# A change to a kernel

A Trainium2 kernel in raw Bass. Each change is traced through the code before it is run; then its result is given, and at the end why.

## The inputs

From the reference program:

~~~python
D_MODEL = 2048
BATCH = 1
SEQ = 256
DEPTH = 2
HEAD_DIM = 128
A_HEADS = 6
A_HALF = HEAD_DIM // 2
A_WIDTH = A_HEADS * HEAD_DIM
B_HEADS = 6
B_WIDTH = B_HEADS * HEAD_DIM
B_Q_RANK = 512
B_KV_RANK = 256
IDX_HEADS = 16
IDX_DIM = 64
TOPK_MAX = 256
C_GROUPS = 4
C_GROUP_DIM = 128
C_WIDTH = C_GROUPS * C_GROUP_DIM
CHUNK = 128
MIX_WIDTH = A_WIDTH + B_WIDTH + C_WIDTH
IN_SIZES = (A_WIDTH, A_WIDTH, A_WIDTH, B_Q_RANK, B_KV_RANK, IDX_DIM, IDX_HEADS, C_WIDTH, C_WIDTH)
IN_COLS = sum(IN_SIZES)
MEM_LEN = 256
X_HEADS = 4
X_DIM = 128
FFN_HIDDEN = ((-(-8 * D_MODEL // 3) + 255) // 256) * 256
REL_BUCKETS = 32
REL_MAX_DIST = 128
REL_HEADS = A_HEADS + B_HEADS
Q_BLOCK = 128
EPS = 1e-6
DEPTH_2 = 1
HEAD_DIM_2 = 64
N_Q_HEADS = D_MODEL // 128
N_KV_HEADS = 4
Q_PER_KV = N_Q_HEADS // N_KV_HEADS
ATTN_W = N_Q_HEADS * HEAD_DIM_2
KV_W = N_KV_HEADS * HEAD_DIM_2
WINDOW = 128
BLOCK = 128
SSM_W = D_MODEL // 2
GROUP = 16
N_GROUPS = SSM_W // GROUP
STATE = 64
NORM_EPS = 1e-6
def setup_inputs(seed=0):
    out = dict(first_inputs(seed))
    for name, value in second_inputs(seed + 1).items():
        if name != "x":
            out[name + "_2"] = value
    return out
def setup_inputs(seed=0):
    import zlib
    import numpy as np
    out = dict(_drawn_inputs(seed))
    spreads = {}
    factors = {'c_ln_g': 2.932,
     'c_ln_b': 6.368,
     'norm_w_2': 8.0,
     'q_norm_w_2': 8.0,
     'k_norm_w_2': 8.0,
     'sinks_2': 8.0,
     'A_re_2': 64.0,
     'A_im_2': 64.0,
     'log_dt_2': 64.0,
     'B_re_2': 64.0,
     'B_im_2': 64.0,
     'C_re_2': 64.0,
     'C_im_2': 64.0,
     'b_glu_2': 53.093}
    for name, (base, spread) in spreads.items():
        noise = np.random.default_rng([zlib.crc32(name.encode()), seed]).standard_normal(out[name].shape)
        drawn = base * np.exp(spread * noise) if base else spread * noise
        out[name] = __import__('jax').numpy.asarray(drawn.astype(out[name].dtype))
    for name, factor in factors.items():
        out[name] = (out[name] * factor).astype(out[name].dtype)
    return out
~~~

## The kernel

This version passes the check below. Parts that the changes do not touch are left out, as marked.

~~~python
import math
from contextlib import ExitStack
import concourse.bass as bass
import numpy as np
from concourse import mybir
F32 = mybir.dt.float32
F32R = mybir.dt.float32r
ALU = mybir.AluOpType
ACT = mybir.ActivationFunctionType
AX = mybir.AxisListType
P = 128
D = 2048
KD = D // P
T = 256
NT = T // P
L = 2
HA, HB, HX = 6, 6, 4
# ... lines 18 to 23 left out
KU = 2
W = 512
SLOTS = 4
# ... lines 27 to 30 left out
        self.name, self.kchunks, self.width, self.form = name, kchunks, width, form
        self.unit, self.index = unit, index
        self.ku = KU * W // width if name in PACKED else KU
        self.units = kchunks // self.ku
        self.parity, self.turn = index % 2, index // 2
        self.end = unit + self.units
        self.blocks = width // P
def plan(specs):
    groups, unit = {}, 0
    for n, (name, kchunks, width, form) in enumerate(specs):
# ... lines 41 to 59 left out
LG, LU = plan(LAYER)
# ... lines 61 to 73 left out
SG, SU = plan(SECOND)
# ... lines 75 to 79 left out
    units = [("unit", g, n) for g in groups for n in range(g.units)]
# ... lines 81 to 100 left out
    for tag, at, pitch, late in (("b", ends["uk1"] + 2, 2.7, (1, 2, 3, 4)),
                                 ("a", ends["va1"] - 2.4, 2, (1, 1.35, 2.35, 3.35))):
# ... lines 103 to 186 left out
    def __init__(self, layer, turn=None):
        self.layer, self.turn = layer, turn
    def n(self, kind, count):
        per, step, before = COUNTS[kind] if isinstance(kind, str) else (kind, 0, 0)
        if self.layer is None:
            return count
        value = self.layer * per + (before + count)
        return value if self.turn is None or not step else self.turn * step + value
# ... lines 195 to 213 left out
def build(nc, stream, x, mem, x_cols, mem_cols, params, rows, post_g, sparams, sinks, onehot, rel, b_rows, c_pack, out,
          toep_scratch, mem_scratch, turn_scratch, map_scratch, b_scratch, u_scratch):
    ctx = ExitStack()
    with ctx:
        place = [nc.sbuf_base + (-nc.sbuf_base) % 512]
        base = place[0]
        ctx.enter_context(nc.sbuf_tensor("arena", [P, (nc.sbuf_usable_end - base) // 4 - 16], F32))
# ... lines 221 to 228 left out
        hi = [sb(f"hi{s}", [P, KU, W], F32R) for s in range(SLOTS)]
        lo = [sb(f"lo{s}", [P, KU, W], F32R) for s in range(SLOTS)]
        h = sb("h", [P, NT, D])
        x_at = place[0]
        xh = sb("xh", [P, KD, T], F32R)
        xl = sb("xl", [P, KD, T], F32R)
# ... lines 235 to 245 left out
        ident = sb("ident", [P, P])
# ... lines 247 to 266 left out
        cq = sb("cq", [P, NT, W])
# ... lines 268 to 281 left out
        qxT = at_offset("qxT", r_at + 8192, [P, HX, T])
# ... lines 283 to 347 left out
        acc = [ctx.enter_context(nc.psum_tensor(f"acc{n}", [P, NT, W], F32)) for n in range(2)]
        tp = [ctx.enter_context(nc.psum_tensor(f"tp{n}", [P, 4, T], F32)) for n in range(2)]
        accC = [a[:, :, :].rearrange("p a (b t) -> p (a b) t", t=T) for a in acc]
        def sem(name):
            return ctx.enter_context(nc.semaphore(name))
        raw_loaded = [sem(f"raw_loaded{s}") for s in range(SLOTS)]
# ... lines 354 to 359 stand in the diff
        tp_read = [sem(f"tp_read{n}") for n in range(2)]
        const_ready = sem("const_ready")
        start_loaded = sem("start_loaded")
# ... lines 363 to 384 left out
        h_quads = sem("h_quads")
# ... lines 386 to 393 left out
        x_pair = sem("x_pair")
        x_half = sem("x_half")
# ... lines 396 to 412 left out
        x_split = sem("x_split")
# ... lines 414 to 474 left out
        pss, prs = small[:, 240:248].rearrange("p (t n) -> p t n", t=NT), small[:, 4:6]
# ... lines 476 to 505 left out
        def take_turn(pe, pos, turn):
            pe.wait_ge(tp_read[turn % 2], pos.n("turn2", turn // 2 + 1))
            return tp[turn % 2]
        def see_turn(eng, pos, turn):
            eng.wait_ge(tp_full, pos.n("turn", turn + 1))
            return tp[turn % 2]
        def after_turn(eng, pos, turn):
            eng.wait_ge(tp_read[turn % 2], pos.n("turn2", turn // 2 + 2))
        def see_group(eng, pos, g):
            eng.wait_ge(unit_used, pos.n("unit", g.end + SLOTS))
            return (accC if g.form == "C" else acc)[g.parity]
        def after_group(eng, pos, g):
            eng.wait_ge(acc_read[g.parity], pos.n("acc", g.turn + 2))
# ... lines 519 to 547 left out
        def _(sp):
# ... lines 549 to 552 left out
            for s in range(SLOTS):
                sp.wait_ge(split_done, s + 1)
                sp.dma_start(flat(raw[s]), stream[s * P:(s + 1) * P, :]).then_inc(raw_loaded[s], 16)
                load_mem(s + 1, max(2, 4 * s), 4 * s + 4)
            with sp.Fori(1, (MU + L * LU + SU) // SLOTS) as i:
                for s in range(SLOTS):
                    sp.wait_ge(split_done, i * SLOTS + (s + 1))
# ... lines 560 to 564 left out
            for t in range(NT):
                if t == 0:
                    sp.wait_ge(out_first, 1)
                else:
                    after_group(sp, Pos(L), SG["out3"])
                sp.dma_start(out[t * P:(t + 1) * P, 3 * W:4 * W], h[:, t, 3 * W:4 * W]).then_inc(out_stored, 16)
# ... lines 571 to 577 stand in the diff
                        pe.wait_ge(acc_read[g.parity], pos.n("acc", g.turn + 1))
                        if also_read is not None:
                            also_read()
                    if unit_ready is not None:
                        unit_ready(n)
                    if quad_ready is not None and n % 2 == 0:
                        quad_ready(n // 2)
                    s = (g.unit + n) % SLOTS
# ... lines 586 to 591 stand in the diff
                            for t in range(NT):
                                o = a[:, t, 0:g.width]
                                ah, al = a_h[:, c, t * P:(t + 1) * P], a_l[:, c, t * P:(t + 1) * P]
                                nc.tensor.matmul(o, ah, high, start=first, stop=False)
                                nc.tensor.matmul(o, ah, low, start=False, stop=False)
                                last = nc.tensor.matmul(o, al, high, start=False, stop=final)
                        else:
                            for b in range(g.blocks):
                                o = a[:, b, :]
                                wh, wl = hi[s][:, k, b * P:(b + 1) * P], lo[s][:, k, b * P:(b + 1) * P]
                                nc.tensor.matmul(o, wh, a_h[:, c, :], start=first and b % 2 == 0, stop=False,
                                                 skip_group_check=True)
                                nc.tensor.matmul(o, wh, a_l[:, c, :], start=False, stop=False, skip_group_check=True)
                                last = nc.tensor.matmul(o, wl, a_h[:, c, :], start=False, stop=final,
                                                        skip_group_check=True)
                    last.then_inc(unit_used, 1)
            def first_unit(pos, g, a_h, a_l):
                s = g.unit % SLOTS
                pe.wait_ge(acc_read[g.parity], pos.n("acc", g.turn + 1))
                pe.wait_ge(hi_done, g.unit + 1)
# ... lines 612 to 617 left out
                pe.wait_ge(split_done, g.unit + 1 + SLOTS)
# ... lines 619 to 622 left out
                last.then_inc(unit_used, 1)
            def last_product(pos, g, a_h, a_l, also_read=None):
# ... lines 625 to 628 left out
                for t in range(NT):
                    for n in range(early, g.units):
                        if n == 0 and t == 0:
                            pe.wait_ge(acc_read[g.parity], pos.n("acc", g.turn + 1))
# ... lines 633 to 635 left out
                        if t == 0:
                            pe.wait_ge(split_done, pos.n("unit", g.unit + n + 1 + SLOTS))
                        for k in range(KU):
                            c = n * KU + k
                            ah, al = a_h[:, c, t * P:(t + 1) * P], a_l[:, c, t * P:(t + 1) * P]
                            nc.tensor.matmul(a[:, t, :], ah, hi[s][:, k, :], start=c == 0, stop=False)
                            nc.tensor.matmul(a[:, t, :], ah, lo[s][:, k, :], start=False, stop=False)
                            last = nc.tensor.matmul(a[:, t, :], al, hi[s][:, k, :], start=False,
                                                    stop=c == g.kchunks - 1)
                        if t == NT - 1:
# ... lines 646 to 651 stand in the diff
                    last = nc.tensor.transpose(o[:, c, t * P:(t + 1) * P], src, ident[:, :])
                if ends:
                    last.then_inc(tp_full, 1)
            def norm(pos, k, tag, turns):
# ... lines 656 to 663 left out
                def quad_ready(q):
                    after_turn(pe, pos, turns[f"{tag}{q}"])
                    if q < 2:
                        transposes(pos, turns[f"{tag}{q + 2}"], part(q + 2, range(NT)))
                return quad_ready
# ... lines 669 to 675 stand in the diff
                def tile(o, q, t):
                    for c in range(4):
                        last = nc.tensor.transpose(o[:, c, t * P:(t + 1) * P],
                                                   h[:, t, (4 * q + c) * P:(4 * q + c + 1) * P], ident[:, :])
                    return last
                def quad(q):
                    o = take_turn(pe, pos, turns[f"{tag}{q}"])
                    for t in range(NT):
                        pe.wait_ge(h_quads, pos.n(24, 8 * k + 2 * q + t + 1))
                        last = tile(o, q, t)
                    last.then_inc(tp_full, 1)
                both = [take_turn(pe, pos, turns[f"{tag}{q}"]) for q in (0, 1)]
# ... lines 688 to 711 stand in the diff
                    if n % 2 == 0:
                        pe.wait_ge(x_half, pos.n(12, n // 2 + 1))
                    else:
                        after_turn(pe, pos, LTP[f"pre{n // 2}"])
                return unit_ready
# ... lines 717 to 723 stand in the diff
                                also_read=squared)
            pe.sem_inc(unit_used, SLOTS)
            pe.wait_ge(const_ready, 1)
            pos = Pos(None)
            def mem_ready(n):
                pe.wait_ge(mem_half, n + 1)
                if n == 2:
                    pe.wait_ge(start_loaded, 32)
                    pe.wait_ge(acc_read[1], 1)
# ... lines 733 to 747 left out
            for n in range(MG["mem_k1"].units):
                product(pos, MG["mem_k1"], xh, xl, only=n, quad_ready=lambda q: pe.wait_ge(mem_split, q + 1))
            product(pos, MG["mem_v1"], xh, xl)
            for layer in range(L):
                pos = Pos(layer)
                ready = raw_norm(pos, 0, "pre", LTP, LG["cq"]) if layer else given_rows(pos)
                for step, *at in MIX:
                    if step == "unit":
                        g, n = at
                        if g is LG["qi0"] and n == 0:
# ... lines 758 to 764 stand in the diff
                            product(pos, g, ckh, ckl, only=n)
                    elif step == "rsb":
                        pe.wait_ge(rs_spread, pos.n(1, 1))
# ... lines 768 to 776 left out
                    elif step == "ix":
# ... lines 778 to 787 left out
                        last.then_inc(tp_full, 1)
                    elif step == "bL":
# ... lines 790 to 795 left out
                        for hh in range(2):
                            hd = 2 * hp + hh
                            last = nc.tensor.matmul(o[:, hh, 0:P * (i + 1)], qbT[:, hd, i * P:(i + 1) * P],
                                                    kbT[:, hd, 0:P * (i + 1)], start=True, stop=True)
                        last.then_inc(tp_full, 1)
                    elif step == "aL":
# ... lines 802 to 812 left out
                        last.then_inc(tp_full, 1)
# ... lines 814 to 818 left out
                    elif step == "bV":
# ... lines 820 to 823 left out
                        for hh in range(2):
                            hd = 2 * hp + hh
# ... lines 826 to 829 left out
                        last.then_inc(tp_full, 1)
                    elif step == "aV":
# ... lines 832 to 838 left out
                        for hh in range(2):
                            hd = 2 * hp + hh
# ... lines 841 to 844 left out
                        last.then_inc(tp_full, 1)
# ... lines 846 to 851 left out
                    elif step == "c":
# ... lines 853 to 857 left out
                                w = PC["c_w"].start + g * P
                                last = nc.tensor.matmul(o[:, g, t * P:(t + 1) * P], cv[:, t, g * P:(g + 1) * P],
                                                        par[:, w:w + P], start=True, stop=True)
# ... lines 861 to 875 stand in the diff
                            last.then_inc(x_logits, 1)
                    last.then_inc(tp_full, 1)
                values = acc[LG["xq"].parity]
                for i in range(NT):
# ... lines 880 to 889 left out
                    last.then_inc(tp_full, 1)
                for i in range(NT):
                    for m in range(2):
                        pe.wait_ge(x_copied, pos.n(4, 2 * i + m + 1))
                        for hd in (2 * m, 2 * m + 1):
                            for b in range(NT):
# ... lines 896 to 903 stand in the diff
                    pe.wait_ge(gated, pos.n("gated", j + 1))
                    transposes(pos, LTP[f"h{j}"], [(c, t, hm[j % 2][:, t, c * P:(c + 1) * P])
                                                   for c in range(4) for t in range(NT)])
                def down(pos, j):
                    after_turn(pe, pos, LTP[f"h{j}"])
                    for n in range(4):
                        if n == 3 and j == NJ - 2:
                            across(pos, NJ - 1)
                        product(pos, LG[f"down{j}_{n}"], hTh, hTl)
                def hidden(pos, j):
                    product(pos, LG[f"gate{j}"], xh, xl)
# ... lines 915 to 921 stand in the diff
                        hidden(Pos(layer, turn), j)
                for j in (NJ - 2, NJ - 1):
                    hidden(pos, j)
                after_turn(pe, pos, LTP[f"h{NJ - 1}"])
                for n in range(3):
                    product(pos, LG[f"down{NJ - 1}_{n}"], h2h, h2l)
# ... lines 928 to 934 stand in the diff
                transposes(pos, STP[f"rsb{t}"], [(0, 0, rs_wide2[:, t, :])])
            product(pos, SG["kv"], xh, xl)
            for step, *at in SMIX:
                if step == "unit":
# ... lines 939 to 952 left out
                elif step == "wL":
# ... lines 954 to 964 left out
                    last.then_inc(tp_full, 1)
# ... lines 966 to 970 left out
                elif step == "wV":
# ... lines 972 to 982 left out
                    last.then_inc(tp_full, 1)
                elif step == "inputs":
# ... lines 985 to 991 left out
                    last.then_inc(tp_full, 1)
                elif step == "outputs":
# ... lines 994 to 1002 left out
                    last.then_inc(tp_full, 1)
            for n in range(2):
                product(pos, SG[f"glub{n}"], ysh, ysl,
                        quad_ready=None if n else lambda q: pe.wait_ge(ys_split, q + 1))
# ... lines 1007 to 1011 left out
            for n in range(4):
                product(pos, SG[f"sp{n}"], prh, prl,
                        quad_ready=None if n else lambda q: pe.wait_ge(glu_split, q + 1))
# ... lines 1015 to 1029 left out
            def ahead(self, pos, g, limit=LU + SLOTS):
                while self.next < min(g.end + self.LEAD, limit):
                    self.split(pos, self.next)
                    self.next += 1
# ... lines 1034 to 1040 left out
        def _(act):
            def split(pos, u):
                s = u % SLOTS
                act.wait_ge(raw_loaded[s], pos.n("raw", 16 * (u // SLOTS + 1)))
                act.wait_ge(unit_used, pos.n("unit", u + 1))
                w = width_of(pos, u)
                nc.scalar.activation(hi[s][:, :, 0:w], raw[s][:, :, 0:w], ACT.Copy).then_inc(hi_done, 1)
            units = Splitter(split)
            def copy_group(pos, g, out, func=ACT.Copy):
                units.ahead(pos, g)
                a = see_group(act, pos, g)
                a = a[:, 0:g.blocks, :] if g.form == "C" else a[:, :, 0:g.width]
                nc.scalar.activation(out, a, func).then_inc(acc_read[g.parity], 1)
            def scaled_group(pos, g, out, func=ACT.Copy):
# ... lines 1055 to 1058 left out
                last.then_inc(acc_read[g.parity], 1)
# ... lines 1060 to 1074 left out
            def norm(pos, k, tag, turns, gain, src, g):
                squares_in(pos, src, k)
                across_high(pos, tag, turns, gain, g)
            def raw_norm(pos, k, tag, turns, gain, g):
# ... lines 1079 to 1086 stand in the diff
                squares_in(pos, h, k)
            def squares_out(pos, branch, groups, added=False):
                for n, g in enumerate(groups):
                    a = acc[g.parity]
                    if n == 3:
                        units.before(pos, g, g.units + (not added) - units.LEAD, LU + SLOTS)
# ... lines 1093 to 1138 left out
            for q in range(4):
                if q:
                    units.before(pos, MG["mem_k0"], (-3, -2, -1, 1)[q], MU)
                if q == 3:
                    act.wait_ge(toep_full, 1)
                    nc.scalar.activation(toep[:, :], acc[1][0:12, 0, 0:TOEP], ACT.Copy).then_inc(toep_copied, 1)
# ... lines 1145 to 1173 left out
            for q in range(4):
# ... lines 1175 to 1177 left out
                act.wait_ge(unit_used, g.unit + 2 * q + 2 + SLOTS)
# ... lines 1179 to 1181 left out
            def mem_values(l):
# ... lines 1183 to 1189 left out
                last.then_inc(acc_read[g.parity], 1)
# ... lines 1191 to 1209 left out
            for q in range(4):
                g = MG["mem_v1"]
                units.before(pos, g, 2 * q + 1, MU + SLOTS)
                act.wait_ge(unit_used, g.unit + 2 * q + 2 + SLOTS)
                for c in range(4 * q, 4 * q + 4):
                    last = nc.scalar.activation(xh[:, c, :], xT[:, c, :], ACT.Copy, scale=pcol("mix_pre_g", c))
                    if c % 2:
                        last.then_inc(x_pair, 1)
# ... lines 1218 to 1224 left out
            for layer in range(L):
# ... lines 1226 to 1234 left out
                for step, *at in MIX:
# ... lines 1236 to 1321 left out
                    elif step == "mix":
# ... lines 1323 to 1328 left out
                            act.wait_ge(gated_c, pos.n(1, 1))
                        act.wait_ge(unit_used, pos.n("unit", LG["cu"].unit + 2 * s + 2 + SLOTS))
                        nc.scalar.activation(xh[:, 4 * s:4 * s + 4, :], mixT[:, 4 * n:4 * n + 4, :], ACT.Copy)\
# ... lines 1332 to 1339 stand in the diff
                        act.wait_ge(x_max, pos.n(4, 2 * i + m + 1))
                        o = tp[LTP[f"xL{i}"] % 2]
                        for hd in (2 * m, 2 * m + 1):
                            last = nc.scalar.activation(xe[i][:, hd, :], o[:, hd, :], ACT.Exp, scale=rsx[:, i:i + 1],
# ... lines 1344 to 1364 left out
                def gate(pos, j):
# ... lines 1366 to 1374 left out
                    last.then_inc(acc_read[g.parity], 1)
# ... lines 1376 to 1461 left out
            def ahead(name):
                units.ahead(pos, SG[name], SU)
            def read_out(name, out, func=ACT.Copy):
# ... lines 1465 to 1467 left out
                nc.scalar.activation(out, a[:, :, :], func).then_inc(acc_read[g.parity], 1)
            def scaled_out(name, out, func=ACT.Copy):
# ... lines 1470 to 1474 left out
                last.then_inc(acc_read[g.parity], 1)
# ... lines 1476 to 1484 left out
            def mix_high(q):
                o = see_turn(act, pos, STP[f"mix{q}"])
                nc.scalar.activation(xh[:, 4 * q:4 * q + 4, :], o[:, :, :], ACT.Copy).then_inc(mix_hi, 1)
# ... lines 1488 to 1606 left out
            for n in range(2):
# ... lines 1608 to 1615 left out
                last.then_inc(acc_read[g.parity], 1)
# ... lines 1617 to 1629 left out
        def _(dve):
            def split(pos, u):
                s = u % SLOTS
                dve.wait_ge(hi_done, pos.n("unit", u + 1))
                w = width_of(pos, u)
                nc.vector.tensor_tensor(lo[s][:, :, 0:w], raw[s][:, :, 0:w], hi[s][:, :, 0:w].bitcast(F32),
                                        ALU.subtract).then_inc(split_done, 1)
            units = Splitter(split)
            def norm(pos, k, tag, turns, gain, src, g, keep=None):
# ... lines 1639 to 1643 left out
                for q in range(4):
                    if q >= 2:
                        units.before(pos, g, 2 * q - 4, g.end)
                    dve.wait_ge(x_hi, pos.n("hi", HIS.get(f"{tag}{q}", q) + 1))
# ... lines 1648 to 1653 left out
                    last.then_inc(tp_read[turns[f"{tag}{q}"] % 2], 1)
            def gains(n):
                return gpost[:, n * W:(n + 1) * W].unsqueeze(1).to_broadcast([P, NT, W])
            def branch_out(pos, k, groups, add=False):
# ... lines 1658 to 1662 left out
                for n, g in enumerate(groups):
# ... lines 1664 to 1679 left out
                    if not add and n < 3:
                        nc.vector.tensor_tensor(part[:, 1, :], a[:, 1, :], row_gain, ALU.mult).then_inc(y_taken, 1)
                        dve.wait_ge(first_squares, pos.n(6, 3 * k + n + 1))
                        nc.vector.tensor_tensor(part[:, 0, :], a[:, 0, :], row_gain, ALU.mult)\
                          .then_inc(acc_read[g.parity], 1)
                    elif not add:
                        dve.wait_ge(out_squares, pos.n(15, 5 * k + 4))
# ... lines 1687 to 1693 stand in the diff
                    elif n < 2:
                        nc.vector.tensor_tensor(part, part, a[:, :, :], ALU.add).then_inc(acc_read[g.parity], 1)
                        dve.wait_ge(out_squares, pos.n(15, 5 * k + n + 1))
                        nc.vector.tensor_tensor(part, part, gains(n), ALU.mult)
                    elif n == 2:
                        nc.vector.tensor_tensor(part[:, 0, :], part[:, 0, :], a[:, 0, :], ALU.add).then_inc(y_third, 1)
                        nc.vector.tensor_tensor(part[:, 1, :], part[:, 1, :], a[:, 1, :], ALU.add)\
                          .then_inc(acc_read[g.parity], 1)
                    else:
                        nc.vector.tensor_tensor(part[:, 0, :], part[:, 0, :], a[:, 0, :], ALU.add).then_inc(y_half, 1)
                        first_sums()
                        units.before(pos, g, g.units - units.LEAD, LU + SLOTS)
                        see_group(dve, pos, g)
# ... lines 1707 to 1719 stand in the diff
                if q == 3 and add:
                    nc.vector.tensor_tensor(y[:, :, cols], y[:, :, cols], gains(q), ALU.mult)
                if add:
                    dve.drain()
                for t in range(NT):
# ... lines 1725 to 1744 stand in the diff
            def maxima(k, src, heads, S, scale):
                nc.vector.tensor_reduce(mx[k % 2][:, 0:heads], src, AX.X, ALU.max)
                dve.drain()
                nc.vector.tensor_scalar(nmx[k % 2][:, 0:heads], mx[k % 2][:, 0:heads], -scale, None, ALU.mult)\
                  .then_inc(max_ready, 1)
            dve.sem_inc(split_done, SLOTS)
            for n in range(2):
                dve.sem_inc(acc_read[n], 1)
# ... lines 1753 to 1768 left out
            def mem_keys(l):
                g = MG[f"mem_k{l}"]
                a = see_group(dve, pos, g)
                nc.vector.tensor_tensor(memkv[:, l, 0, :].rearrange("p (b t) -> p b t", t=T), a[:, :, :],
                                        rsb[:, :].unsqueeze(1).to_broadcast([P, 4, T]), ALU.mult)\
                  .then_inc(acc_read[g.parity], 1)
# ... lines 1775 to 1839 left out
            for q in range(4):
                units.before(pos, MG["mem_v1"], 2 * q + 1, MU + SLOTS)
                for c in range(4):
                    if c % 2 == 0:
                        dve.wait_ge(x_pair, 2 * q + c // 2 + 1)
# ... lines 1845 to 1847 left out
                    if c == 1:
                        last.then_inc(x_half, 1)
                last.then_inc(tp_read[LTP[f"pre{q}"] % 2], 1)
            dve.wait_ge(x_loaded, 32)
            dve.sem_inc(h_quads, 8)
            units.next -= MU
            for layer in range(L):
# ... lines 1855 to 1867 left out
                for step, *at in MIX:
# ... lines 1869 to 1880 left out
                    elif step == "out" and at[0] in ("qk0", "qk1", "qk2"):
# ... lines 1882 to 1888 left out
                        last.then_inc(acc_read[g.parity], 1)
# ... lines 1890 to 1898 left out
                    elif step == "bq":
                        dve.wait_ge(x_hi, pos.n("hi", HIS["bq"] + 1))
# ... lines 1901 to 1905 left out
                    elif step == "bkv":
                        dve.wait_ge(x_hi, pos.n("hi", HIS["bkv"] + 1))
# ... lines 1908 to 2034 left out
                    elif step == "out" and at[0] == "cu":
                        a = see_group(dve, pos, LG["cu"])
                        nc.vector.tensor_tensor(lg[0][:, :, :], a[:, :, :], rsb[:, :].unsqueeze(1).to_broadcast([P, 4, T]),
                                                ALU.mult).then_inc(acc_read[LG["cu"].parity], 1)
# ... lines 2039 to 2043 left out
                    elif step == "mix":
# ... lines 2045 to 2049 left out
                        nc.vector.tensor_tensor(xl[:, 4 * s:4 * s + 4, :], mixT[:, 4 * n:4 * n + 4, :],
                                                xh[:, 4 * s:4 * s + 4, :].bitcast(F32), ALU.subtract)\
                          .then_inc(mix_split, 1)
                branch_out(pos, 0, [LG[f"wo{n}"] for n in range(4)])
                raw_norm(pos, 1, "xpre", LTP, lambda c: pcol("x_pre_g", c), LG["xq"])
# ... lines 2055 to 2060 stand in the diff
                        dve.wait_ge(x_logits, pos.n(2, i + 1))
                    else:
                        see_turn(dve, pos, LTP[f"xL{i}"])
# ... lines 2064 to 2088 left out
                for i in range(NT):
                    dve.wait_ge(x_hi, pos.n("hi", HIS[f"xV{i}"] + 1))
                    nc.vector.tensor_tensor(cql[:, :, i * P:(i + 1) * P],
                                            acc[LG["xq"].parity][:, i, :].rearrange("p (a b) -> p a b", b=P),
                                            cqh[:, :, i * P:(i + 1) * P].bitcast(F32), ALU.subtract).then_inc(x_split, 1)
                branch_out(pos, 1, [LG[f"xo{n}"] for n in range(4)])
                raw_norm(pos, 2, "fpre", LTP, lambda c: pcol("f_pre_g", c), LG["gate0"])
                def across(pos, j):
                    dve.wait_ge(x_hi, pos.n("hi", HIS[f"h{j}"] + 1))
# ... lines 2098 to 2101 left out
                def gate(pos, j):
# ... lines 2103 to 2112 left out
                    last.then_inc(acc_read[g.parity], 1)
                    dve.drain().then_inc(gated, 1)
                def down(pos, j):
                    for n in range(4):
# ... lines 2117 to 2126 left out
                        nc.vector.tensor_tensor(y[:, :, n * W:(n + 1) * W], y[:, :, n * W:(n + 1) * W], a[:, :, :],
                                                ALU.add).then_inc(acc_read[g.parity], 1)
# ... lines 2129 to 2191 left out
            def ahead(name):
                units.ahead(pos, SG[name], SU)
# ... lines 2194 to 2213 left out
            def by_rows(name, out):
                g = SG[name]
                a = see_group(dve, pos, g)
                return nc.vector.tensor_tensor(out, a[:, :, :], rsb2[:, :].unsqueeze(1).to_broadcast([P, 4, T]),
                                               ALU.mult).then_inc(acc_read[g.parity], 1)
# ... lines 2219 to 2251 left out
            for step, *at in SMIX:
# ... lines 2253 to 2272 left out
                elif step == "out":
# ... lines 2274 to 2284 left out
                    elif name in ("ap0", "ap1", "ap2", "ap3"):
# ... lines 2286 to 2288 left out
                        nc.vector.tensor_tensor(y[:, :, n * W:(n + 1) * W], sgr[:, :, :], a[:, :, :], ALU.mult)\
                          .then_inc(acc_read[g.parity], 1)
# ... lines 2291 to 2367 left out
            for n in range(2):
# ... lines 2369 to 2377 left out
                last.then_inc(acc_read[g.parity], 1)
# ... lines 2379 to 2391 left out
            for n in range(4):
# ... lines 2393 to 2400 left out
                nc.vector.tensor_tensor(gate, gate, a[:, :, :], ALU.mult).then_inc(acc_read[g.parity], 1)
# ... lines 2402 to 2407 left out
            for n in range(3):
# ... lines 2409 to 2412 left out
                nc.vector.tensor_tensor(part, part, a[:, :, :], ALU.add).then_inc(acc_read[g.parity], 1)
# ... lines 2414 to 2582 left out
def layer_params(a, l):
    lam_init = 0.8 - 0.6 * math.exp(-0.3 * l)
    ones = np.ones((P, 1), np.float32)
    cols = {"mix_pre_g": columns(a["mix_pre_g"][l]),
# ... lines 2587 to 2596 left out
def second_blocks(a):
# ... lines 2598 to 2603 left out
    for n in range(4):
        cols = slice(n * W, (n + 1) * W)
# ... lines 2606 to 2609 left out
def second_params(a):
    state = lambda v: np.asarray(v).reshape(32, P).T
    cols = {"norm_w": columns(a["norm_w_2"]), "mem_g": columns(a["mem_g"]), "q_w": np.tile(a["q_norm_w_2"], 2)[:, None],
# ... lines 2613 to 2666 left out
~~~

## The check

Each version is built for the chip and then run in the instruction-level simulator with its race detector on. The run must end, and the outputs must be finite and agree with the reference within bounds. A version can fail by a data race, a semaphore race, a deadlock, NaN or inf, wrong values, a read of memory that it has not written, or a refusal by the build. The simulator fills memory that was never written with NaN and refuses most reads of bytes that still belong to an earlier tile. The race detector takes semaphore waits and drains, with what follows from them, as order. Queue order serves between TensorE's matmuls and transposes, except in the row-tile case below; on another engine it does not order a compute instruction's write after an earlier compute instruction's read, whatever the distance. It also counts as data races, when nothing orders them, two engines on one PSUM bank and 32-partition quadrant, reads included; two matmuls from different row tiles of one tiling mode into one bank and quadrant; and two Pool instructions in which different Q7 cores both read or both write the same 16 partitions, the cores being counted from each operand's start partition. A wait on an engine's compute instruction covers its earlier compute instructions. Most reads of SBUF or PSUM bytes last written under another tensor's name are refused, padding included.

## Change 1, to the kernel above

~~~diff
--- before.py
+++ after.py
@@ -354,6 +354,11 @@
         hi_done = sem("hi_done")
         split_done = sem("split_done")
         out_first = sem("out_first")
+        h_first = sem("h_first")
+        tp_first = sem("tp_first")
+        x_low_first = sem("x_low_first")
+        q_first = sem("q_first")
+        q_second = sem("q_second")
         unit_used = sem("unit_used")
         acc_read = [sem(f"acc_read{n}") for n in range(2)]
         tp_full = sem("tp_full")
@@ -571,7 +576,8 @@
             sp.wait_ge(out_stored, 80)
         @block.tensor
         def _(pe):
-            def product(pos, g, a_h, a_l, only=None, quad_ready=None, unit_ready=None, also_read=None):
+            def product(pos, g, a_h, a_l, only=None, quad_ready=None, unit_ready=None, also_read=None,
+                        chunk_ready=None):
                 a = (accC if g.form == "C" else acc)[g.parity]
                 for n in range(g.units) if only is None else (only,):
                     if n == 0:
@@ -586,6 +592,8 @@
                     pe.wait_ge(split_done, pos.n("unit", g.unit + n + 1 + SLOTS))
                     for k in range(g.ku):
                         c = n * g.ku + k
+                        if chunk_ready is not None:
+                            chunk_ready(c)
                         first, final = c == 0, c == g.kchunks - 1
                         high, low = part_of(hi[s], g, k), part_of(lo[s], g, k)
                         if g.form == "T":
@@ -646,6 +654,23 @@
                             last.then_inc(unit_used, 1)
                     if t == 0:
                         last.then_inc(first_tile, 1)
+            def tile_product(pos, g, a_h, a_l, tile_ready):
+                pe.wait_ge(acc_read[g.parity], pos.n("acc", g.turn + 1))
+                for t in range(NT):
+                    tile_ready(t)
+                    for n in range(g.units):
+                        s = (g.unit + n) % SLOTS
+                        if t == 0:
+                            pe.wait_ge(split_done, pos.n("unit", g.unit + n + 1 + SLOTS))
+                        for k in range(KU):
+                            c = n * KU + k
+                            o = acc[g.parity][:, t, :]
+                            ah, al = a_h[:, c, t * P:(t + 1) * P], a_l[:, c, t * P:(t + 1) * P]
+                            nc.tensor.matmul(o, ah, hi[s][:, k, :], start=c == 0, stop=False)
+                            nc.tensor.matmul(o, ah, lo[s][:, k, :], start=False, stop=False)
+                            last = nc.tensor.matmul(o, al, hi[s][:, k, :], start=False, stop=c == g.kchunks - 1)
+                        if t == NT - 1:
+                            last.then_inc(unit_used, 1)
             def transposes(pos, turn, blocks, begins=True, ends=True):
                 o = take_turn(pe, pos, turn) if begins else tp[turn % 2]
                 for c, t, src in blocks:
@@ -669,7 +694,7 @@
             def stay_warm(into, src, n):
                 for _ in range(n):
                     nc.tensor.matmul(acc[into][:, 0, :], src[:, 0, 0:P], src[:, 0:2, :], start=True, stop=True)
-            FILL_IN = {0: (6, 3, 4), 1: (1, 4, 4), 2: (3, 3, 4)}
+            FILL_IN = {0: (6, 3, 3), 1: (1, 4, 3), 2: (3, 3, 3)}
             def raw_norm(pos, k, tag, turns, g):
                 src = cqh if k else h2h
                 before, between, behind = FILL_IN[k]
@@ -688,24 +713,39 @@
                 pe.wait_ge(acc_read[g.parity], pos.n("acc", g.turn + 1))
                 if k:
                     pe.wait_ge(out_squares, pos.n(15, 5 * (k - 1) + 3))
-                for t in range(NT):
-                    stay_warm(g.parity, src, (before, between)[t])
-                    for q in (0, 1):
-                        pe.wait_ge(h_quads, pos.n(24, 8 * k + 2 * t + q + 1))
-                        last = tile(both[q], q, t)
-                        if t == NT - 1:
-                            last.then_inc(tp_full, 1)
+                stay_warm(g.parity, src, before)
+                for q in (0, 1):
+                    pe.wait_ge(h_quads, pos.n(24, 8 * k + q + 1))
+                    tile(both[q], q, 0)
+                stay_warm(g.parity, src, between)
+                pe.wait_ge(h_first, pos.n(3, k))
+                for c in range(4):
+                    if c == 2:
+                        pe.wait_ge(h_quads, pos.n(24, 8 * k + 3))
+                    last = nc.tensor.transpose(both[0][:, c, P:2 * P], h[:, 1, c * P:(c + 1) * P], ident[:, :])
+                    if c == 1:
+                        last.then_inc(tp_first, 1)
+                last.then_inc(tp_full, 1)
                 def unit_ready(n):
                     q = n // 2
                     if n == 0:
                         stay_warm(g.parity, src, behind)
-                    if n % 2 == 0:
+                        pe.wait_ge(x_low_first, pos.n(3, k))
+                    elif n % 2 == 0:
                         pe.wait_ge(x_half, pos.n(12, 4 * k + q + 1))
                     else:
+                        if n == 1:
+                            pe.wait_ge(h_quads, pos.n(24, 8 * k + 4))
+                            tile(both[1], 1, 1).then_inc(tp_full, 1)
                         after_turn(pe, pos, turns[f"{tag}{q}"])
                         if q < 2:
                             quad(q + 2)
                 return unit_ready
+            def second_chunk(pos, k):
+                def chunk_ready(c):
+                    if c == 1:
+                        pe.wait_ge(x_half, pos.n(12, 4 * k + 1))
+                return chunk_ready
             def given_rows(pos):
                 pe.sem_inc(tp_full, 4)
                 def unit_ready(n):
@@ -717,7 +757,9 @@
             def branch_products(pos, k, tag, a_h, a_l, quad_ready=None):
                 for n in range(4):
                     squared = None if n < 2 else (lambda: pe.wait_ge(out_squares, pos.n(15, 5 * k + n - 1)))
-                    if n == 3:
+                    if n == 0 and k == 1:
+                        tile_product(pos, LG["xo0"], a_h, a_l, lambda t: pe.wait_ge(x_split, pos.n(2, t + 1)))
+                    elif n == 3:
                         last_product(pos, LG[f"{tag}{n}"], a_h, a_l, also_read=squared)
                     else:
                         product(pos, LG[f"{tag}{n}"], a_h, a_l, quad_ready=None if n else quad_ready,
@@ -758,7 +800,8 @@
                             after_turn(pe, pos, LTP["bq"])
                             after_turn(pe, pos, LTP["bkv"])
                         if g.kchunks == KD:
-                            product(pos, g, xh, xl, only=n, unit_ready=ready if g is LG["cq"] else None)
+                            product(pos, g, xh, xl, only=n, unit_ready=ready if g is LG["cq"] else None,
+                                    chunk_ready=second_chunk(pos, 0) if g is LG["cq"] else None)
                         elif g.kchunks == 4:
                             product(pos, g, cqh, cql, only=n)
                         else:
@@ -861,15 +904,18 @@
                         last.then_inc(tp_full, 1)
                 branch_products(pos, 0, "wo", xh, xl, lambda q: pe.wait_ge(mix_split, pos.n(4, q + 1)))
                 ready = raw_norm(pos, 1, "xpre", LTP, LG["xq"])
-                product(pos, LG["xq"], xh, xl, unit_ready=ready)
+                product(pos, LG["xq"], xh, xl, unit_ready=ready, chunk_ready=second_chunk(pos, 1))
                 free = LG["xo0"]
                 pe.wait_ge(acc_read[free.parity], pos.n("acc", free.turn + 1))
-                stay_warm(free.parity, xl, 4)
-                after_group(pe, pos, LG["xq"])
+                stay_warm(free.parity, xl, 3)
                 pe.wait_ge(memkv_loaded, pos.n(32, 32))
                 for i in range(NT):
                     o = take_turn(pe, pos, LTP[f"xL{i}"])
                     for hd in range(HX):
+                        if i == 0 and hd == 0:
+                            pe.wait_ge(q_first, pos.n(1, 1))
+                        elif i == 0 and hd == 2:
+                            pe.wait_ge(q_second, pos.n(1, 1))
                         last = nc.tensor.matmul(o[:, hd, :], qxT[:, hd, i * P:(i + 1) * P], kmT[:, hd, :],
                                                 start=True, stop=True)
                         if hd == 1:
@@ -896,8 +942,6 @@
                                 last = nc.tensor.matmul(values[:, i, hd * P:(hd + 1) * P], vm[:, b, hd * P:(hd + 1) * P],
                                                         xz[i][:, hd, b * P:(b + 1) * P], start=b == 0, stop=b == 1)
                     last.then_inc(x_values, 1)
-                stay_warm(free.parity, xl, 5)
-                pe.wait_ge(x_split, pos.n(2, 2))
                 branch_products(pos, 1, "xo", cqh, cql)
                 ready = raw_norm(pos, 2, "fpre", LTP, LG["gate0"])
                 def across(pos, j):
@@ -915,7 +959,7 @@
                     across(pos, j - 1)
                     product(pos, LG[f"up{j}"], xh, xl)
                     down(pos, j - 1)
-                product(pos, LG["gate0"], xh, xl, unit_ready=ready)
+                product(pos, LG["gate0"], xh, xl, unit_ready=ready, chunk_ready=second_chunk(pos, 2))
                 product(pos, LG["up0"], xh, xl)
                 with pe.Fori(0, (NJ - 1) // 2 - 1) as turn:
                     for j in (1, 2):
@@ -928,7 +972,7 @@
                 last_product(pos, LG[f"down{NJ - 1}_3"], h2h, h2l)
             pos = Pos(L)
             ready = raw_norm(pos, 0, "norm", STP, SG["q0"])
-            product(pos, SG["q0"], xh, xl, unit_ready=ready)
+            product(pos, SG["q0"], xh, xl, unit_ready=ready, chunk_ready=second_chunk(pos, 0))
             product(pos, SG["q1"], xh, xl)
             pe.wait_ge(rs_spread, pos.n(1, 1))
             for t in range(NT):
@@ -1079,8 +1123,12 @@
                 for q in range(4):
                     if q:
                         units.before(pos, g, 2 * q - 2, g.end)
-                    o = see_turn(act, pos, turns[f"{tag}{q}"])
+                    o = tp[turns[f"{tag}{q}"] % 2]
                     for c in range(4):
+                        if q == 0 and c == 0:
+                            act.wait_ge(tp_first, pos.n(3, k))
+                        elif c == (2 if q == 0 else 0):
+                            see_turn(act, pos, turns[f"{tag}{q}"])
                         last = nc.scalar.activation(xh[:, 4 * q + c, :], o[:, c, :], ACT.Copy, scale=gain(4 * q + c))
                         if c % 2:
                             last.then_inc(x_pair, 1)
@@ -1332,8 +1380,11 @@
                           .then_inc(mix_hi, 1)
                 squares_out(pos, 0, [LG[f"wo{n}"] for n in range(4)])
                 raw_norm(pos, 1, "xpre", LTP, lambda c: pcol("x_pre_g", c), LG["xq"])
-                copy_group(pos, LG["xq"], qxT[:, :, :])
-                act.drain()
+                units.ahead(pos, LG["xq"])
+                a = see_group(act, pos, LG["xq"])
+                nc.scalar.activation(qxT[:, 0:2, :], a[:, 0:2, :], ACT.Copy).then_inc(q_first, 1)
+                act.wait_ge(q_second, pos.n(1, 1))
+                act.drain().then_inc(acc_read[LG["xq"].parity], 1)
                 nc.scalar.activation(small[:, 252:253], small[:, 253:254], ACT.Exp)
                 for i in range(NT):
                     for m in range(2):
@@ -1687,7 +1738,7 @@
                         nc.vector.tensor_tensor(part[:, 0, :], a[:, 0, :], row_gain, ALU.mult)
                         dve.drain()
                         dve.wait_ge(out_roots, pos.n(6, 2 * k + 1))
-                        add_tile(0)
+                        add_first_tile()
                         dve.wait_ge(out_squares, pos.n(15, 5 * k + 5))
                         nc.vector.tensor_tensor(part[:, 1, :], a[:, 1, :], row_gain, ALU.mult)\
                           .then_inc(acc_read[g.parity], 1)
@@ -1707,13 +1758,13 @@
                         nc.vector.tensor_tensor(part[:, 1, :], part[:, 1, :], a[:, 1, :], ALU.add).then_inc(y_half, 1)
                         dve.drain().then_inc(acc_read[g.parity], 1)
                         dve.wait_ge(out_roots, pos.n(6, 2 * k + 1))
-                        add_tile(0)
+                        add_first_tile()
                 dve.drain()
                 dve.wait_ge(out_roots, pos.n(6, 2 * k + 2))
-            def add_tile(t):
+            def add_first_tile():
                 for q in (0, 1):
                     cols = slice(q * W, (q + 1) * W)
-                    nc.vector.scalar_tensor_tensor(h[:, t, cols], y[:, t, cols], prs[:, t:t + 1], h[:, t, cols],
+                    nc.vector.scalar_tensor_tensor(h[:, 0, cols], y[:, 0, cols], prs[:, 0:1], h[:, 0, cols],
                                                    ALU.mult, ALU.add).then_inc(h_quads, 1)
             def add_quad(q, add=False):
                 cols = slice(q * W, (q + 1) * W)
@@ -1725,20 +1776,28 @@
                     nc.vector.scalar_tensor_tensor(h[:, t, cols], y[:, t, cols], prs[:, t:t + 1], h[:, t, cols],
                                                    ALU.mult, ALU.add).then_inc(h_quads, 1)
             def raw_norm(pos, k, tag, turns, gain, g, add=False):
-                add_tile(1)
-                if add:
-                    late = y[:, :, 2 * W:3 * W]
-                    nc.vector.tensor_tensor(late, late, gains(2), ALU.mult)
+                for n in range(2):
+                    cols = slice(n * W // 2, (n + 1) * W // 2)
+                    nc.vector.scalar_tensor_tensor(h[:, 1, cols], y[:, 1, cols], prs[:, 1:2], h[:, 1, cols],
+                                                   ALU.mult, ALU.add).then_inc((h_first, h_quads)[n], 1)
                 for q in range(4):
                     o = tp[turns[f"{tag}{q}"] % 2]
                     for c in range(4):
+                        if q == 0 and c == 2:
+                            nc.vector.scalar_tensor_tensor(h[:, 1, W:2 * W], y[:, 1, W:2 * W], prs[:, 1:2],
+                                                           h[:, 1, W:2 * W], ALU.mult, ALU.add).then_inc(h_quads, 1)
                         if c % 2 == 0:
                             dve.wait_ge(x_pair, pos.n(24, 8 * k + 2 * q + c // 2 + 1))
                         last = nc.vector.scalar_tensor_tensor(xl[:, 4 * q + c, :], o[:, c, :], gain(4 * q + c),
                                                               xh[:, 4 * q + c, :].bitcast(F32), ALU.mult, ALU.subtract)
                         if c == 1:
                             last.then_inc(x_half, 1)
+                        elif q == 0 and c == 0:
+                            last.then_inc(x_low_first, 1)
                     last.then_inc(tp_read[turns[f"{tag}{q}"] % 2], 1)
+                    if q == 0 and add:
+                        late = y[:, :, 2 * W:3 * W]
+                        nc.vector.tensor_tensor(late, late, gains(2), ALU.mult)
                     if q < 2:
                         add_quad(q + 2, add)
                     units.before(pos, g, 2 * q, g.end)
@@ -2055,6 +2114,8 @@
                 units.ahead(pos, LG["xq"])
                 dve.wait_ge(in_roots, pos.n("norm", 2 * NT))
                 nc.vector.tensor_scalar(rsx, rs, SCALE_B, None, ALU.mult)
+                a = see_group(dve, pos, LG["xq"])
+                nc.vector.tensor_copy(qxT[:, 2:4, :], a[:, 2:4, :]).then_inc(q_second, 1)
                 dve.drain()
                 def x_maxima(i, m):
                     if m == 0:
~~~

### Trace

1. The hunks in order.
- New semaphores `h_first`, `tp_first`, `x_low_first`, `q_first`, `q_second`.
- `product` gains a `chunk_ready(c)` hook.
- New `tile_product`: tile-outer loop into `acc[g.parity][:, t, :]`, using `split_done` and `unit_used`.
- `FILL_IN`: fewer warm-up matmuls.
- TensorE `raw_norm`: tile 1 of `both[0]` is split by chunk. Tile 1 of `both[1]` moves to unit 1. New waits on `h_first` and `x_low_first`, new increment of `tp_first`. New `second_chunk` waits on `x_half`.
- `xo0` goes through `tile_product` with per-tile `x_split` waits; the old `x_split` wait and a `stay_warm` are removed.
- `cq`, `xq`, `gate0` and `q0` receive `second_chunk`.
- `after_group(xq)` on TensorE is replaced by `q_first` and `q_second` waits.
- ScalarE `raw_norm`: chunks 0 and 1 wait on `tp_first`.
- ScalarE copies `qxT[:, 0:2]`, VectorE copies `qxT[:, 2:4]`.
- VectorE: `add_tile` becomes `add_first_tile`; tile 1 is added in three pieces; the `late` multiply moves.

2. How does `n` count for an integer kind? `COUNTS[kind] if isinstance(kind, str) else (kind, 0, 0)` gives `layer * per + count`. So `pos.n(3, k)` is `3 * layer + k`.

3. How often do the three new norm semaphores rise? TensorE has `ready = raw_norm(pos, 0, "pre", LTP, LG["cq"]) if layer else given_rows(pos)`, so layer 0 skips k=0. The calls run (0,1), (0,2), (1,0), (1,1), (1,2), (2,0), which are ordinals 1 to 6. `3 * layer + k` gives 1, 2, 3, 4, 5, 6. Each call raises `h_first`, `tp_first` and `x_low_first` once. The ScalarE and VectorE k=0 call sites are left out. The printed `dve.sem_inc(h_quads, 8)` and the `x_pair` and `x_half` loops before the layers stand in for that call and raise none of the new semaphores. The counts agree with the six ordinals.

4. `h_quads` order in one call, base 8k. Increments +1 and +2 come from `add_first_tile` (tile 0, columns 0:512 and 512:1024). `h_first` covers tile 1, columns 0:256. Then +3 covers 256:512 and +4 covers 512:1024. `add_quad(2)` gives +5 and +6, and `add_quad(3)` gives +7 and +8. TensorE reads chunks 0 and 1 (columns 0:256) after `h_first`, chunks 2 and 3 after `8 * k + 3`, and `tile(both[1], 1, 1)` after `8 * k + 4`. `quad(2)` waits 8k+5 and 8k+6, and `quad(3)` waits 8k+7 and 8k+8. The total is still eight, matching the per-layer 24.

5. Can the deferred transpose form a cycle? +4 is issued at q=0, c=2, before the second `x_pair` wait. It needs only the first `x_pair`, which ScalarE raises after `tp_first`. TensorE raises `tp_first` after `h_first`, which VectorE issues first.
- Unit 0 waits `x_low_first` (c=0), then `x_half` 4k+1 at chunk 1 (c=1).
- Unit 1 waits +4, raises `tp_full` for turn q=1, then `after_turn(q=0)`. That needs the second `x_pair`, which needs the `tp_full` already raised after `both[0]`.
- `units.before(pos, g, 2 * q - 2, ...)` on ScalarE at q=1 precedes `see_turn`. Its body is left out. With argument 0 it follows the same unit 0 position as before.
- `tp_full` still rises twice, in order q=0 then q=1.
No printed cycle appears.

6. PSUM banks of `tp[n]`, shape [128, 4, 256] fp32. A chunk is 1024 bytes, so chunks 0 and 1 fill one 2 KiB bank and chunks 2 and 3 the next. After `tp_first`, ScalarE reads the first bank while TensorE writes chunks 2 and 3 in the second. The Trainium skill, "PSUM — Partial Sum Buffer", states that two engines on different banks run clean and that matmuls complete in program order. So `tp_first` also covers the tile 0 transposes. VectorE reads chunks 0 and 1 only after `x_pair` on ScalarE's c=1, so the two readers never share a bank. ScalarE's c=2 waits `see_turn`, closing the second bank.

7. May ScalarE overwrite `xh` chunks 0 and 1 earlier than before? `tp_first` fires on a TensorE transpose issued after every earlier matmul that read `xh`, and a wait covers that engine's earlier instructions. VectorE's earlier reads of `xh` are covered through `h_first`, which TensorE waited on. For unit 0, `x_low_first` covers `xl[:, 0]` and, through `x_pair`, `xh[:, 0:2]`. `x_half` 4k+1 covers `xl[:, 1]` at c == 1. In layer 0, `second_chunk(pos, 0)` waits `x_half` ≥ 1, which `given_rows` already met.

8. The moved `late` multiply writes `y[:, :, 2W:3W]` just before `add_quad(2, add)`. There `if add: dve.drain()` stands between the write and the read. The three tile 1 pieces write disjoint columns of `h` after the `dve.drain()` ending `branch_out`.

9. The `xq` split. The matmuls read `qxT[:, hd, ...]`, and the old copy filled [128, 4, 256], so `a` is `accC`. Blocks 0 and 1 are the first bank and blocks 2 and 3 the second. ScalarE reads `a[:, 0:2]`, VectorE reads `a[:, 2:4]`, so no bank is shared. Both wait `see_group` first. Both engines may read PSUM, and the destination is fp32 SBUF under the name `qxT`. `q_first` and `q_second` rise once a layer against `layer + 1`. `acc_read` still rises once, on a drain after the `q_second` wait, so it covers both readers.

10. `qxT` is placed `at_offset` over other tensors. Is VectorE's new write ordered after their last readers? `see_group` waits `unit_used` on the last `xq` matmul. That matmul follows VectorE's `tp_read` of q=3 and, through `x_pair`, ScalarE's last norm copy. This is the chain that ordered the old write, and it also covers VectorE's own earlier reads. The aliased names are left out.

11. The removed `after_group(pe, pos, LG["xq"])` also guarded `values = acc[LG["xq"].parity]`. TensorE waits `q_first` and `q_second` before those matmuls, covering both readers directly. The `acc_read` semaphores alternate by parity, and the next increment on this one needs `xo1`, which TensorE starts only after waiting on this increment.

12. `tile_product` for `xo0`. The operands are `cqh` and `cql` with four chunks, so two units in two distinct slots. Both must be resident before any `unit_used` fires at t=1. Splitting unit u waits `unit_used` ≥ u+1, meaning unit u−4 is used, and those are `xq` units already finished. `unit_used` rises twice, as in `product`.
- Each tile has its own bank with `start=c == 0`.
- `x_split` 2·layer+1 covers `cql[:, :, 0:128]` and, through `x_hi`, `cqh`. The value 2·layer+2 covers tile 1.
- During tile 0, VectorE still reads `acc[xq.parity][:, 1]`. `free = LG["xo0"]` is warmed while `xq` is being read in the passing order, and parity is `index % 2` with `xo0` next, so the output is the other `acc`.
- `xo1` writes the `values` banks after the second `x_split` wait, which follows VectorE's last read.
- Whether `xo0` is packed (`g.ku` against `KU`) is left out; `last_product` uses `KU` for `xo3`.

13. Removed `stay_warm` calls carried no waits, and `pe.wait_ge(x_split, pos.n(2, 2))` reappears as `tile_ready(1)`.

14. Weighing. Counts, banks and waits close on the printed lines, with no fault certain or shown possible. The riskiest new access is ScalarE's early read of `tp` chunks 0 and 1 while TensorE still writes chunks 2 and 3. It is closed by `act.wait_ge(tp_first, pos.n(3, k))` together with the bank boundary at chunk 2. The remaining doubt lies in the unprinted `Splitter.before` and the aliases of `qxT`. The forecast is a pass.

Verdict before the run: it passes the check (chance of passing: 80 in 100).

### Result

The version passed the check.

## Why change 1 passed

A near version failed with a data race:

~~~text
PsumBankConflict: PSUM bank conflict (core 0): DVE READ(tp1) and the earlier Activation READ(tp1) both use PSUM bank 6, partitions 0-31, and nothing orders them: the earlier instruction is Activation instruction #338 and engine DVE is only synchronized with Activation instructions through #337.
Prior Instruction I-15073 : ACT Activation out=[dt.float32r@xh_62_set+256:[[4096, 128], [1, 256]]] in=[dt.float32@tp1_set+256:[[1024, 128], [1, 256]], 0, dt.float32@par_66_set+17:[[569, 128], [1, 1]], 0] func=ActivationFunctionType.Copy  update:S[x_pair]++1
[cut]
~~~

From that version to this one:

~~~diff
--- before.py
+++ after.py
@@ -357,5 +357,4 @@
         h_first = sem("h_first")
         tp_first = sem("tp_first")
-        x_first = sem("x_first")
         x_low_first = sem("x_low_first")
         q_first = sem("q_first")
@@ -1134,6 +1133,4 @@
                         if c % 2:
                             last.then_inc(x_pair, 1)
-                        elif q == 0 and c == 0:
-                            last.then_inc(x_first, 1)
                 squares_in(pos, h, k)
             def squares_out(pos, branch, groups, added=False):
@@ -1790,9 +1787,5 @@
                             nc.vector.scalar_tensor_tensor(h[:, 1, W:2 * W], y[:, 1, W:2 * W], prs[:, 1:2],
                                                            h[:, 1, W:2 * W], ALU.mult, ALU.add).then_inc(h_quads, 1)
-                        if q == 0 and c == 0:
-                            dve.wait_ge(x_first, pos.n(3, k))
-                        elif q == 0 and c == 1:
-                            dve.wait_ge(x_pair, pos.n(24, 8 * k + 1))
-                        elif c % 2 == 0:
+                        if c % 2 == 0:
                             dve.wait_ge(x_pair, pos.n(24, 8 * k + 2 * q + c // 2 + 1))
                         last = nc.vector.scalar_tensor_tensor(xl[:, 4 * q + c, :], o[:, c, :], gain(4 * q + c),
~~~

The weakest place is the early start on the first transpose turn of `raw_norm`. `tp[n]` is [128, 4, 256] fp32, so a chunk is 1024 bytes per partition and chunks 0 and 1 share one 2 KiB bank. The Trainium skill, "PSUM — Partial Sum Buffer", states that two engines on one bank and quadrant collide, reads against reads included. The check counts the same.

TensorE is kept off ScalarE's bank because `tp_first` rises at `c == 1`, and the remaining transposes go to chunks 2 and 3. VectorE is kept off by `if c % 2 == 0: dve.wait_ge(x_pair, ...)`. `x_pair` rises only on ScalarE's odd chunk, when it has finished with that bank.

The near version released VectorE's chunk 0 on `dve.wait_ge(x_first, pos.n(3, k))`, and `x_first` rose after ScalarE's chunk 0 alone. The message matches this. VectorE is synchronized through #337, while #338 (I-15073) reads `tp1_set+256`, which is chunk 1, and carries `x_pair++1`. The VectorE instruction is cut off; it is likely the `xl` chunk 0 read, at different columns of bank 6. Message and skill page agree. Chip behaviour of either version: not run.

The trace in hindsight. The forecast was right. Step 6 decided it: chunks 0 and 1 form one bank, and VectorE reads them "only after `x_pair` on ScalarE's c=1". Step 14 named the TensorE against ScalarE overlap as riskiest, while the near version broke on the two-reader pair from step 6.

Steps 3, 5, 10 and 12 rested on left-out lines: the k=0 call sites, `Splitter.before`, the `qxT` aliases, and `xo0`'s chunk count and packing. The parity claims in steps 11 and 12 rested on the left-out group order. The pass settles these doubts for the simulator run only.

To carry over. When a wait is split so that an engine reads part of a PSUM tile earlier, compute which chunks share a 2 KiB bank. Check that each release point falls after the other engine's last access to that bank, including read against read.
